# A change to a kernel

A Trainium2 kernel in raw Bass. Each change is traced through the code before it is run; then its result is given, and at the end why.

## The inputs

From the reference program:

~~~python
D_MODEL = 1024
BATCH = 1
SEQ = 1024
DEPTH = 1
GRID_W = 64
CTX_LEN = 256
EPS = 1e-6
GLA_HEADS = 4
GLA_DK = D_MODEL // 16
GLA_DV = D_MODEL // 8
GLA_QK = GLA_HEADS * GLA_DK
GLA_V = GLA_HEADS * GLA_DV
GLA_RANK = 16
GLA_TAU = 16.0
GLA_CHUNK = 16
GDN_HEADS = 4
GDN_DK = D_MODEL // 8
GDN_DV = D_MODEL // 8
GDN_QK = GDN_HEADS * GDN_DK
GDN_V = GDN_HEADS * GDN_DV
GDN_CONV_DIM = 2 * GDN_QK + GDN_V
CONV_W = 3
GDN_CHUNK = 64
D_MIX = GLA_V + GDN_V
D_FF = 4 * D_MODEL
PROJ_WIDTHS = (GLA_QK, GLA_QK, GLA_V, GLA_V, GLA_RANK, GDN_CONV_DIM, GDN_V, 2 * GDN_HEADS, 2 * GDN_HEADS)
PROJ_DIM = GLA_QK * 2 + GLA_V * 2 + GLA_RANK + GDN_CONV_DIM + GDN_V + 4 * GDN_HEADS
kernel_name = "hybrid_gla_gdn_prefix_dit"
_drawn_inputs = setup_inputs
def setup_inputs(seed: int = 0) -> dict:
    key = jax.random.key(seed)
    ks = jax.random.split(key, 20)
    f32 = jnp.float32
    def nrm(k, shape, scale):
        return jax.random.normal(k, shape, f32) * scale
    x = nrm(ks[0], (BATCH, SEQ, D_MODEL), 1.0)
    c = nrm(ks[1], (BATCH, D_MODEL), 1.0)
    ctx = nrm(ks[2], (BATCH, CTX_LEN, D_MODEL), 1.0)
    c_ctx = nrm(ks[3], (D_MODEL,), 1.0)
    w_ada = nrm(ks[4], (DEPTH, D_MODEL, 6 * D_MODEL), 0.5 * D_MODEL ** -0.5)
    b_ada = nrm(ks[5], (DEPTH, 6 * D_MODEL), 0.01)
    norm1_g = 1.0 + nrm(ks[6], (DEPTH, D_MODEL), 0.02)
    norm2_g = 1.0 + nrm(ks[7], (DEPTH, D_MODEL), 0.02)
    w_in = nrm(ks[8], (DEPTH, D_MODEL, PROJ_DIM), D_MODEL ** -0.5)
    gla_w_lr = nrm(ks[9], (DEPTH, 2, GLA_RANK, GLA_QK), GLA_RANK ** -0.5)
    gla_b_lr = nrm(ks[10], (DEPTH, 2, GLA_QK), 0.1)
    gdn_conv_w = nrm(ks[11], (DEPTH, CONV_W, GDN_CONV_DIM), CONV_W ** -0.5)
    gdn_a_log = jnp.log(jax.random.uniform(ks[12], (DEPTH, 2, GDN_HEADS), f32, 1.0, 16.0))
    dt = jnp.exp(jax.random.uniform(ks[13], (DEPTH, 2, GDN_HEADS), f32, math.log(1e-3), math.log(1e-1)))
    gdn_dt_bias = dt + jnp.log(-jnp.expm1(-dt))
    gla_norm_g = 1.0 + nrm(ks[14], (DEPTH, GLA_DV), 0.02)
    gdn_norm_g = 1.0 + nrm(ks[15], (DEPTH, GDN_DV), 0.02)
    w_out = nrm(ks[16], (DEPTH, D_MIX, D_MODEL), D_MIX ** -0.5)
    w_ff1 = nrm(ks[17], (DEPTH, D_MODEL, D_FF), D_MODEL ** -0.5)
    w_ff2 = nrm(ks[18], (DEPTH, D_FF, D_MODEL), D_FF ** -0.5)
    final_norm_g = 1.0 + nrm(ks[19], (D_MODEL,), 0.02)
    return {"x": x, "c": c, "ctx": ctx, "c_ctx": c_ctx, "w_ada": w_ada, "b_ada": b_ada,
            "norm1_g": norm1_g, "norm2_g": norm2_g, "w_in": w_in, "gla_w_lr": gla_w_lr,
            "gla_b_lr": gla_b_lr, "gdn_conv_w": gdn_conv_w, "gdn_a_log": gdn_a_log,
            "gdn_dt_bias": gdn_dt_bias, "gla_norm_g": gla_norm_g, "gdn_norm_g": gdn_norm_g,
            "w_out": w_out, "w_ff1": w_ff1, "w_ff2": w_ff2, "final_norm_g": final_norm_g}
def setup_inputs(seed=0):
    import zlib
    import numpy as np
    out = dict(_drawn_inputs(seed))
    spreads = {}
    factors = {'ctx': 3.652,
     'c_ctx': 5.712,
     'b_ada': 3.335,
     'norm1_g': 7.681,
     'norm2_g': 19.709,
     'gla_b_lr': 8.0,
     'gla_norm_g': 29.598,
     'gdn_norm_g': 29.979,
     'final_norm_g': 8.16}
    for name, (base, spread) in spreads.items():
        noise = np.random.default_rng([zlib.crc32(name.encode()), seed]).standard_normal(out[name].shape)
        drawn = base * np.exp(spread * noise) if base else spread * noise
        out[name] = __import__('jax').numpy.asarray(drawn.astype(out[name].dtype))
    for name, factor in factors.items():
        out[name] = (out[name] * factor).astype(out[name].dtype)
    return out
~~~

## The kernel

This version passes the check below. Parts that the changes do not touch are left out, as marked.

~~~python
from contextlib import ExitStack
import numpy as np
import concourse.bass as bass
from concourse import mybir
F32 = mybir.dt.float32
F32R = mybir.dt.float32r
ALU = mybir.AluOpType
ACT = mybir.ActivationFunctionType
AX = mybir.AxisListType
P = 128
D = 1024
KT = D // P
NLAT, NCTX = 1024, 256
NTOK = NLAT + NCTX
TL, TC = NLAT // P, NCTX // P
NT = TL + TC
C = 64
# ... lines 18 to 22 left out
RANK = 16
LEVELS = 6
# ... lines 25 to 27 left out
GLA_SCALE = (QK_A // NH) ** -0.5
# ... lines 29 to 33 left out
class Alloc:
    def __init__(self, nc, ctx, tag=""):
        self.nc, self.ctx, self.tag, self.sems = nc, ctx, tag, []
    def sb(self, name, shape, dt=F32):
        return self.ctx.enter_context(self.nc.sbuf_tensor(name, shape, dt))
    def ps(self, name, shape, dt=F32):
        return self.ctx.enter_context(self.nc.psum_tensor(name, shape, dt))
    def sem(self, name):
        if not self.sems:
            self.ctx.callback(self.clear_sems)
        self.sems.append(self.nc.alloc_semaphore(name=self.tag + name))
        return self.sems[-1]
# ... lines 46 to 56 left out
def modulate_phase(nc, A, K, S):
    with ExitStack() as ctx:
# ... lines 59 to 61 left out
        TOGETHER = ((0, 1), (1, 1), (2, 2), (4, 2), (6, 2), (8, 2))
# ... lines 63 to 70 left out
        rows = m.sb("rows", [P, P])
# ... lines 72 to 84 left out
        pad_done, wpad_done, c_silu = m.sem("pad_done"), m.sem("wpad_done"), m.sem("c_silu")
# ... lines 86 to 112 left out
        def _(sp):
# ... lines 114 to 146 left out
        def _(act):
# ... lines 148 to 223 left out
        def _(dve):
# ... lines 225 to 230 left out
            def diagonal(r):
                t0, n = TOGETHER[r]
# ... lines 233 to 317 left out
        def _(pool):
# ... lines 319 to 321 left out
        def _(pe):
# ... lines 323 to 375 left out
def project_phase(nc, A, K, S):
    with ExitStack() as ctx:
        m = Alloc(nc, ctx, "proj_")
        W = 256
        UNITS = [("small", 0, 48, 0),
# ... lines 381 to 383 left out
                 ("ka", OFF_KA, W, 0), ("qa", OFF_QA, W, 0),
                 ("va", OFF_VA, W, 0), ("va", OFF_VA + W, W, 2),
                 ("gate", OFF_GA, W, 0), ("gate", OFF_GA + W, W, 1),
# ... lines 387 to 393 stand in the diff
        wlo = m.sb("wlo", [P, 2, KT, W], F32R)
        room = m.sb("room", [P, 11520])
        tok_sb = room[:, :2560].rearrange("p (x t n) -> p x t n", x=2, n=P)
# ... lines 397 to 412 stand in the diff
        za = m.sb("za", [P, NT, 8])
        zb = m.sb("zb", [P, NT, 8])
        zc = m.sb("zc", [P, NT, 8])
        ps_main = m.ps("ps_main", [P, 3, 512])
        ps_sq = m.ps("ps_sq", [P, 3, 512])
        ps_tr = m.ps("ps_tr", [P, 2, 512])
        ld_w = [m.sem("ld_w0"), m.sem("ld_w1")]
        ld_s = m.sem("ld_s")
        hi_done, lo_done = m.sem("p_hi_done"), m.sem("p_lo_done")
        main_ready, main_out = m.sem("main_ready"), m.sem("main_out")
        conv_done, z_done, sq_done = m.sem("conv_done"), m.sem("z_done"), m.sem("sq_done")
        ss_ready, lnss_done, rs_done, n_done = m.sem("ss_ready"), m.sem("lnss_done"), m.sem("rs_done"), m.sem("n_done")
        tr_ready, tr_out = m.sem("tr_ready"), m.sem("tr_out")
        st_n = [m.sem("st_n0"), m.sem("st_n1")]
# ... lines 427 to 443 stand in the diff
        ld_sums, ab_kept, g_ready = m.sem("ld_sums"), m.sem("ab_kept"), m.sem("pg_ready")
        sm_act, sm_dve, row_ready, row_out, st_row = (
# ... lines 446 to 452 stand in the diff
            if kind == "small":
                for s in range(3):
                    outs.append((u, kind, 0, s))
            elif kind in ("k", "v", "q", "ka", "qa"):
# ... lines 457 to 471 stand in the diff
            out_by[u] = i + 1
        conv_tiles = [(u, j) for u, un in enumerate(UNITS) if un[0] in ("k", "v", "q") for j in range(2)]
        conv_no = {x: i for i, x in enumerate(conv_tiles)}
        kinds = [UNITS[u][0] for u, _ in conv_tiles]
        def n_norm(i):
            return sum(k != "v" for k in kinds[:i])
        def n_turn(i):
            return sum(k != "q" for k in kinds[:i])
# ... lines 480 to 500 stand in the diff
        def turned_store(i):
            u, j = conv_tiles[i]
            return (S["kt"] if kinds[i] == "k" else S["vt"]), UNITS[u][3] + j
        @block.sync
        def _(sp):
            wv = A["w_in"].rearrange("(k p) n -> p k n", p=P)
            def load_unit(u):
                kind, col, width, _ = UNITS[u]
                if u >= 3:
                    sp.wait_ge(lo_done, u - 2)
                sp.dma_start(raw[:, u % 2], wv[:, :, col:col + width]).then_inc(ld_w[u % 2], 16)
# ... lines 512 to 519 stand in the diff
                sp.dma_start(late[g % NL].rearrange("p (k n) -> p k n", n=P), av[:, :, c0:c0 + P]).then_inc(ld_a[g % NL], 16)
            load_unit(1)
            sp.dma_start(wlr[0:RANK, :], A["gla_w_lr"].rearrange("z r n -> r z n")).then_inc(ld_s, 16)
            sp.dma_start(wlr[RANK:RANK + 1, :], A["gla_b_lr"].rearrange("(a z) n -> a (z n)", a=1)).then_inc(ld_s, 16)
            sp.dma_start(alog[:], A["gdn_a_log"].rearrange("z h -> (z h)").partition_broadcast(P)).then_inc(ld_s, 16)
            sp.dma_start(dtb[:], A["gdn_dt_bias"].rearrange("z h -> (z h)").partition_broadcast(P)).then_inc(ld_s, 16)
            def load_sums():
                sp.wait_ge(main_ready, 3)
# ... lines 528 to 534 stand in the diff
                    dst = S["kin"][s:s + n]
                elif kind == QIN:
                    dst = S["qin"][t0:t0 + n]
                else:
# ... lines 539 to 545 stand in the diff
                sp.dma_start(S["gate"][t, :, 3 * W:4 * W], t_sb[:, nt % 4]).then_inc(st_g[t % 4], 16)
            load_unit(2)
# ... lines 548 to 575 stand in the diff
            pool.memset(raT[:], 1.0).then_inc(init_done, 1)
            pool.memset(restart[:], 1.0).then_inc(init_done, 1)
            pool.wait_ge(init_done, 3)
            pool.memset(restart[:].rearrange("p (x n) -> p x n", n=PW)[:, :, 0], 0.0).then_inc(init_done, 1)
            def store_norm(i):
# ... lines 581 to 584 left out
                dst = S["k"] if kinds[i] == "k" else S["q"]
                pool.dma_start(dst[TC:NT, :, head, :].rearrange("t p n -> p t n"),
                               n_sb[:, n % 2, :NLAT].rearrange("p (t n) -> p t n", n=P)).then_inc(st_n[n % 2], 16)
                if kinds[i] == "k":
                    pool.dma_start(dst[0:TC, :, head, :].rearrange("t p n -> p t n"),
                                   n_sb[:, n % 2, NLAT:].rearrange("p (t n) -> p t n", n=P)).then_inc(st_n[n % 2], 16)
            def store_turned(i):
                dst, head = turned_store(i)
# ... lines 593 to 611 left out
            for u, (kind, _, _, h0) in enumerate(UNITS):
                if kind in ("va", "gate"):
                    for t in range(TL if kind == "gate" else NT):
# ... lines 615 to 621 left out
                        dst = (S["va"][pos_of(t), :, h0 * P:h0 * P + W] if kind == "va"
# ... lines 623 to 634 left out
        def _(act):
            table = [None]
            def log_exp():
                if table[0] != "log_exp":
                    act.preload_act_table_set("natural_log_exp_and_others")
                table[0] = "log_exp"
# ... lines 641 to 662 left out
            def finish_norm(i):
# ... lines 664 to 668 left out
                log_exp()
                act.wait_ge(ss_ready, k + 1)
                act.activation(sq_sb[:, :n], ps_sq[:, :, :].rearrange("p s n -> p (s n)")[:, :n], ACT.Ln,
                               bias=eps[:]).then_inc(lnss_done, 1)
                act.wait_ge(lnss_done, k + 1)
                act.activation(sq_sb[:, :n], sq_sb[:, :n], ACT.Exp, scale=-0.5).then_inc(rs_done, 1)
# ... lines 675 to 697 stand in the diff
                for z in range(2):
                    act.activation(K.ga_a[:, s:s + 2 * n, z].rearrange("p (t c) a -> p t a c", c=2),
                                   view(cs, 4 * n * PW * z + C, [[4 * PW, n], [2 * PW, 2], [PW, 2]]),
                                   ACT.Exp, scale=GLA_DECAY).then_inc(rate_out, 1)
            for i, (u, kind, j, s) in enumerate(outs):
                act.wait_ge(main_ready, i + 1)
                if kind == "small":
                    t0, n = SEG[s]
                    act.activation(raT[0:RANK, t0:t0 + n], ps_main[0:RANK, i % 3, :n], ACT.Copy).then_inc(rt_out, 1)
                    act.activation(raT[32:48, t0:t0 + n], ps_main[32:48, i % 3, :n], ACT.Copy).then_inc(main_out, 1)
                    if s == 2:
                        log_exp()
                        act.wait_ge(ab_turned, 1)
                        act.activation(small[:].rearrange("p t n -> p (t n)"), ps_sq[:, 0, :NT * 16], ACT.Copy).then_inc(ab_out, 1)
                        act.wait_ge(ab_dve, 1)
                        act.activation(zb[:], za[:], ACT.Abs).then_inc(ab_act, 1)
                        act.activation(nea[:], alog[:], ACT.Exp).then_inc(ab_act, 1)
                        act.wait_ge(ab_act, 2)
                        act.activation(zb[:], zb[:], ACT.Exp, scale=-1.0).then_inc(ab_act, 1)
# ... lines 717 to 734 stand in the diff
                    if s == 0 and cn >= 1:
                        act.wait_ge(conv_done, cn)
                    act.activation(u_sb[:, t0:t0 + n], ps_main[:, i % 3, :n], ACT.Copy).then_inc(main_out, 1)
# ... lines 738 to 741 left out
                elif kind in ("ka", "qa"):
                    t0, n = SEG[s]
# ... lines 744 to 746 left out
                    act.activation(qk[:, t0 // P:(t0 + n) // P, 0 if kind == "qa" else 1, j],
                                   ps_main[:, i % 3, :n].rearrange("p (t n) -> p t n", n=P), ACT.Copy,
                                   scale=(GLA_SCALE if kind == "qa" else 1.0)).then_inc(main_out, 1)
                    if kind == "ka" and j == 0 and s == 0:
                        finish_norm(len(conv_tiles) - 1)
                else:
# ... lines 753 to 758 left out
                    act.activation(t_sb[:, nt % 4], ps_main[:, i % 3, :W],
                                   ACT.Silu if kind == "gate" else ACT.Copy).then_inc(main_out, 1)
                    nt += 1
                    if (u, j) == (VA, 3):
# ... lines 763 to 765 left out
                        act.activation(K.gcol, sums(0), ACT.Copy).then_inc(sm_act, 1)
                        act.activation(K.sm[:, :, :, 2], sums(1), ACT.Exp).then_inc(sm_act, 1)
                        act.activation(K.sm[:, :, :, 3], sums(0), ACT.Copy).then_inc(sm_act, 1)
                        act.activation(K.egc, sums(0), ACT.Exp).then_inc(sm_act, 1)
                        act.activation(K.aB.rearrange("p c d t h -> p (c d t h)"), ps_tr[:, 0, 160:320], ACT.Exp).then_inc(sm_act, 1)
                    if (u, j) == (VA + 1, 3):
# ... lines 772 to 783 stand in the diff
        def _(dve):
            step = [0]
            def then_step(ins):
# ... lines 787 to 789 left out
            def split(u):
                dve.wait_ge(hi_done, u)
                w = UNITS[u][2]
                dve.tensor_tensor(wlo[:, u % 2, :, :w], raw[:, u % 2, :, :w], whi[:, u % 2, :, :w].bitcast(F32),
                                  ALU.subtract).then_inc(lo_done, 1)
# ... lines 795 to 834 left out
            def turn_out(cn, groups):
# ... lines 836 to 840 left out
                for r in groups:
                    t0, n = TURNS[r]
# ... lines 843 to 849 left out
            dve.tensor_tensor(za[:], small[:, :, 0:8], dtb[:].unsqueeze(1).broadcast_to([P, NT, 8]),
                              ALU.add).then_inc(ab_dve, 1)
# ... lines 852 to 854 left out
            then_step(dve.scalar_tensor_tensor(za[:], za[:], -1.0, nea[:].unsqueeze(1).broadcast_to([P, NT, 8]),
                                               ALU.mult, ALU.mult))
# ... lines 857 to 859 left out
            dve.wait_ge(ab_act, 5)
            then_step(dve.tensor_scalar(zc[:], zc[:], 1.0, None, ALU.add))
            then_step(dve.reciprocal(zc[:], zc[:]))
# ... lines 863 to 900 stand in the diff
                else:
                    by = qk[:, t0:t0 + n].rearrange("p t z a n -> p z t (a n)")
                dve.tensor_tensor(w, w, by, ALU.mult).then_inc(wt_done, 1)
            def token_scales():
                half = lambda c: slice(c * C, (c + 1) * C)
# ... lines 906 to 908 left out
                dve.scalar_tensor_tensor(K.sm[:, :, :, 0], K.egc, -1.0, K.beta[:], ALU.mult, ALU.mult).then_inc(sm_dve, 1)
                dve.wait_ge(sm_dve, 2)
                for n in range(2):
                    dve.tensor_copy(K.smn[half(n), n], K.sm[half(n), 0])
                    for s in range(NT):
# ... lines 914 to 941 stand in the diff
                    if cn >= 1:
                        norm(cn - 1)
                    turn_out(cn - 2, (2,))
                if kind == "ka" and j == 0 and s == 0:
# ... lines 946 to 955 stand in the diff
                    split(u + 1)
            dve.wait_ge(sel_done, NLATE)
            dve.tensor_copy(K.mod[:, 32:40, 1], K.cols[:, 56:64])
            dve.tensor_tensor(K.mod[:, 16:48, 0], ps_sq[:, 1, :NLATE], K.cols[:, 16:48], ALU.add)
        @block.tensor
        def _(pe):
            def late_columns(g):
                pe.wait_ge(ld_a[g % NL], 16 * (g // NL + 1))
                if g == 0:
                    pe.wait_ge(lnss_done, 8)
                if g >= 2:
                    pe.wait_ge(ar_out, g - 1)
                w = late[g % NL].rearrange("p (k n) -> p k n", n=P)
                for k in range(KT):
# ... lines 970 to 975 stand in the diff
            def turn_small():
                pe.wait_ge(main_out, 3)
                for t in range(NT):
                    last = pe.transpose(ps_sq[:, 0, t * 16:(t + 1) * 16], raT[32:48, t * P:(t + 1) * P], K.ident[32:48, 32:48])
# ... lines 980 to 997 left out
            def sums(cn):
# ... lines 999 to 1006 left out
                for s in range(2 if kinds[cn] == "q" else 3):
                    t0, n = SEG[s]
                    last = pe.matmul(ps_sq[:, s, :n], K.ones[:], sq_sb[:, t0:t0 + n], start=True, stop=True)
                last.then_inc(ss_ready, 1)
            def turn(cn, groups):
# ... lines 1012 to 1014 left out
                if kinds[cn] == "k":
                    pe.wait_ge(n_done, n_norm(cn) + 1)
                    src = n_sb[:, n_norm(cn) % 2]
                else:
                    pe.wait_ge(z_done, cn + 1)
                    src = z_sb[:, cn % 2]
                for r in groups:
                    t0, n = TURNS[r]
# ... lines 1023 to 1025 left out
                    for i in range(n):
                        last = pe.transpose(ps_tr[:, f % 2, i * P:(i + 1) * P], src[:, (t0 + i) * P:(t0 + i + 1) * P],
                                            K.ident[:])
                    last.then_inc(tr_ready, 1)
            for i, (u, kind, j, s) in enumerate(outs):
                b, width = u % 2, UNITS[u][2]
                if u:
# ... lines 1033 to 1046 stand in the diff
                                   K.hhi[:, k, t0:t0 + n], K.hlo[:, k, t0:t0 + n], k == 0, k == KT - 1)
                    last.then_inc(main_ready, 1)
                elif kind in ("va", "gate"):
                    ts = slice(j * P, (j + 1) * P)
                    if (u, j) == (VA, 0):
                        running_sums()
                    if (u, j) == (VA + 1, 0):
# ... lines 1054 to 1057 left out
                    last.then_inc(main_ready, 1)
# ... lines 1059 to 1063 left out
                else:
                    t0, n = SEG[s]
                    cs = slice(j * P, (j + 1) * P)
                    for k in range(KT):
                        last = mm3(pe, ps_main[:, i % 3, :n], whi[:, b, k, cs], wlo[:, b, k, cs],
                                   K.hhi[:, k, t0:t0 + n], K.hlo[:, k, t0:t0 + n], k == 0, k == KT - 1)
                    last.then_inc(main_ready, 1)
                    cn = conv_no.get((u, j), len(conv_tiles) if (kind, j) == ("ka", 0) else 0)
                    last_s = 1 if kind == "q" else 2
                    if kind == "k" and cn == 0 and s == 0:
                        turn_small()
                    if cn >= 1 and s == (0 if kind == "ka" else 1):
# ... lines 1076 to 1081 stand in the diff
    with ExitStack() as ctx:
        m = Alloc(nc, ctx, "mix_")
        R2 = range(2)
        lev_m, inc_m, str_m = m.sb("lev_m", [P, 2, LEVELS, C]), m.sb("inc_m", [P, 2, C]), m.sb("str_m", [P, 2, C])
        eye, smask = m.sb("eye", [P, C]), m.sb("smask", [P, LEVELS + 1, C])
# ... lines 1087 to 1112 left out
        ld_lev, ld_inc, ld_sel, init_done = m.sem("ld_lev"), m.sem("ld_inc"), m.sem("ld_smask"), m.sem("mx_init")
# ... lines 1114 to 1138 left out
        def part(d, n):
# ... lines 1140 to 1148 left out
        def view(t, off, dims):
            base = t[:]
            return bass.AP(base.tensor, base.offset + off, [base.ap[0]] + dims)
        block = ctx.enter_context(nc.Block())
        @block.sync
        def _(sp):
# ... lines 1155 to 1244 left out
        def _(pool):
            pool.memset(st[:], 0.0).then_inc(init_done, 1)
            def weigh(s):
                pool.wait_ge(ld_rows, 128 * (s + 1))
                if s == 0:
                    pool.wait_ge(ld_inc, 32)
                pool.tensor_tensor(bbc[:], bbc[:], str_m[:].unsqueeze(2).broadcast_to([P, 2, NH, C]),
                                   ALU.mult).then_inc(bm_done, 1)
                pool.wait_ge(bm_done, s + 1)
                pool.wait_ge(e_done, s + 1)
                pool.tensor_tensor(bbc[:], ebc[:], bbc[:], ALU.mult).then_inc(eb_done, 1)
                if lat(s):
                    pool.wait_ge(eb_done, s + 1)
                    pool.tensor_tensor(ebc[:], ebc[:], inc_m[:].unsqueeze(2).broadcast_to([P, 2, NH, C]),
                                       ALU.mult).then_inc(em_done, 1)
# ... lines 1260 to 1283 left out
        def _(act):
# ... lines 1285 to 1362 left out
        def _(dve):
# ... lines 1364 to 1411 left out
            def accumulate(s, g):
                to = atg[:].rearrange("p (a x) j -> p x a j", x=2)
# ... lines 1414 to 1430 left out
            def advance(s):
                for c in R2:
# ... lines 1433 to 1437 left out
                    to = 2 * s + c
# ... lines 1439 to 1441 left out
            def context_back(i):
                to = 2 * TC - 2 - i
# ... lines 1444 to 1487 left out
        def _(pe):
# ... lines 1489 to 1697 left out
def merge_phase(nc, A, K, S):
    with ExitStack() as ctx:
# ... lines 1700 to 1726 left out
        def _(sp):
# ... lines 1728 to 1731 left out
            def gate(t):
                if t >= 2:
                    sp.wait_ge(gated, t - 1)
                sp.dma_start(gates[:, t % 2], S["gate"][tile(t)]).then_inc(ld_gates[t % 2], 16)
# ... lines 1736 to 1766 left out
        def _(pool):
# ... lines 1768 to 1770 left out
            def gate(t):
# ... lines 1772 to 1782 left out
        def _(act):
# ... lines 1784 to 1846 left out
        def _(dve):
# ... lines 1848 to 1850 left out
            def output(t, i):
                cs = slice(i * 512, (i + 1) * 512)
# ... lines 1853 to 1866 left out
            def scale(t):
# ... lines 1868 to 1929 left out
        def _(pe):
# ... lines 1931 to 1966 left out
            def product(t, i, ks):
                cs = slice(i * 512, (i + 1) * 512)
# ... lines 1969 to 1994 left out
def mlp_phase(nc, A, K, S, out):
    PAIRS = FF // (2 * P)
    GP = 4
# ... lines 1998 to 2004 left out
    at = {x: n for n, x in enumerate(hidden)}
# ... lines 2006 to 2730 left out
def hybrid_block(nc, A, out):
# ... lines 2732 to 2735 left out
    S = {n: nc.dram_tensor("s_" + n, s, F32, kind=SCRATCH).ap() for n, s in dram.items()}
# ... lines 2737 to 2790 left out
~~~

## The check

Each version is built for the chip and then run in the instruction-level simulator with its race detector on. The run must end, and the outputs must be finite and agree with the reference within bounds. A version can fail by a data race, a semaphore race, a deadlock, NaN or inf, wrong values, a read of memory that it has not written, or a refusal by the build. The simulator fills memory that was never written with NaN and refuses most reads of bytes that still belong to an earlier tile. The race detector takes semaphore waits and drains, with what follows from them, as order. Queue order serves between TensorE's matmuls and transposes, except in the row-tile case below; on another engine it does not order a compute instruction's write after an earlier compute instruction's read, whatever the distance. It also counts as data races, when nothing orders them, two engines on one PSUM bank and 32-partition quadrant, reads included; two matmuls from different row tiles of one tiling mode into one bank and quadrant; and two Pool instructions in which different Q7 cores both read or both write the same 16 partitions, the cores being counted from each operand's start partition. A wait on an engine's compute instruction covers its earlier compute instructions. Most reads of SBUF or PSUM bytes last written under another tensor's name are refused, padding included.

## Change 1, to the kernel above

~~~diff
--- before.py
+++ after.py
@@ -387,7 +387,7 @@
                  ("gate", OFF_GB, W, 2), ("gate", OFF_GB + W, W, 3)]
         NU = len(UNITS)
         VA = [un[0] for un in UNITS].index("va")
-        LRSEG = (0, 2, 1)
+        LRSEG = (2, 0, 1)
         PW = C + 1
         raw = m.sb("raw", [P, 2, KT, W])
         whi = m.sb("whi", [P, 2, KT, W], F32R)
@@ -397,16 +397,16 @@
         u_sb, y_sb, sq_sb = (room[:, 2560 + NTOK * i:2560 + NTOK * (i + 1)] for i in range(3))
         z_sb, n_sb = (room[:, 6400 + 2560 * i:8960 + 2560 * i].rearrange("p (x n) -> p x n", x=2) for i in range(2))
         qk = room[:, :5120].rearrange("p (t z a n) -> p t z a n", t=NT, z=2, a=2)
-        cs_lat, cs_ctx = room[:, 5120:7200], m.sb("cs_ctx", [P, 1040])[:]
-        slots = [room[:, 7200 + 2048 * i:9248 + 2048 * i] for i in range(2)]
+        cs_ctx = m.sb("cs_ctx", [P, 1040])[:]
+        cs_of = [room[:, 5120:7200], room[:, 7200:9280], cs_ctx]
+        slots = [room[:, x:x + 1024] for x in (9280, 10304, 0)]
         restart = m.sb("restart", [P, 2 * PW])
         t_sb = m.sb("t_sb", [P, 4, W])
         small = m.sb("small", [P, NT, 16])
         eps = m.sb("eps", [P, 1])
         wlr = m.sb("wlr", [RANK + 1, 512])
         raT = m.sb("raT", [48, NTOK])
-        lr_e = m.sb("lr_e", [P, 512])
-        lr_x = m.sb("lr_x", [P, 512])
+        lr_e = m.sb("lr_e", [P, 2, 512])
         alog = m.sb("alog", [P, 8])
         dtb = m.sb("dtb", [P, 8])
         nea = m.sb("nea", [P, 8])
@@ -427,17 +427,18 @@
         st_tok, st_qk = [m.sem("st_tok0"), m.sem("st_tok1")], m.sem("st_qk")
         pad_done = m.sem("pad_done")
         cs_done, df_done, ex_done, wt_done, rate_out = (m.sem(n) for n in ("cs_done", "df_done", "ex_done", "wt_done", "rate_out"))
-        st_w = [m.sem(f"st_w{i}") for i in range(2)]
+        st_w = [m.sem(f"st_w{i}") for i in range(3)]
         st_t = [m.sem(f"st_t{i}") for i in range(4)]
         conv_step = m.sem("conv_step")
         init_done, rt_out, ab_turned, ab_out = m.sem("init_done"), m.sem("rt_out"), m.sem("ab_turned"), m.sem("ab_out")
-        lr_abs, lr_exp, lr_ln, lr_done = m.sem("lr_abs"), m.sem("lr_exp"), m.sem("lr_ln"), m.sem("lr_done")
+        lr_ready, lr_abs, lr_exp, lr_ln, lr_done = (m.sem(n) for n in ("lr_ready", "lr_abs", "lr_exp", "lr_ln", "lr_done"))
         ab_act, ab_dve = m.sem("ab_act"), m.sem("ab_dve")
         SEG = [(0, 512), (512, 512), (1024, 256)]
         LATE0 = 2 * D
         NLATE = (NADA - LATE0) // P
-        arow = lr_x[:, :2 * P].rearrange("p (x n) -> p x n", n=P)
-        late = [room[:, x:x + KT * P] for x in (0, KT * P, 4 * KT * P)]
+        sum_m = m.sb("sum_m", [P, 3, 2, P])
+        arow = sum_m[:, 1:3].rearrange("p x d n -> p (x d n)")[:, 2 * P:4 * P].rearrange("p (x n) -> p x n", n=P)
+        late = [cs_ctx[:, :KT * P], lr_e[:].rearrange("p x n -> p (x n)"), room[:, 4 * KT * P:5 * KT * P]]
         NL = len(late)
         ld_a = [m.sem(f"ld_a{i}") for i in range(NL)]
         ar_ready, ar_out, sel_done = m.sem("ar_ready"), m.sem("ar_out"), m.sem("sel_done")
@@ -446,7 +447,6 @@
             m.sem("psm_act"), m.sem("psm_dve"), m.sem("row_ready"), m.sem("row_out"), m.sem("st_row"))
         st_g = [m.sem(f"st_g{i}") for i in range(4)]
         LAST_GATE = NU - 1
-        sum_m = m.sb("sum_m", [P, 3, 2, P])
         rowt = sum_m[:80].rearrange("p x d n -> p (x d n)")[:, :3 * P]
         outs = []
         for u, (kind, _, width, h0) in enumerate(UNITS):
@@ -457,15 +457,9 @@
                 for j in range(2):
                     for s in range(2 if kind in ("q", "qa") else 3):
                         outs.append((u, kind, j, s))
-                        if kind == "qa":
-                            outs.append((u, "lr", 2 * j + s, 0))
             else:
                 for t in range(TL if kind == "gate" else NT):
                     outs.append((u, kind, t, 0))
-                    if u == VA and t < 4:
-                        outs.append((u, "lr", 4 + t, 0))
-                    if u == VA + 1 and t >= 6:
-                        outs.append((u, "lr", 2 + t, 0))
         out_by = {}
         for i, (u, kind, j, _) in enumerate(outs):
             out_by[(u, kind, j)] = i + 1
@@ -480,21 +474,32 @@
         NSTORES = 2 * NT + 4 * TL
         NTR = 3
         TURNS = ((0, 4), (4, 4), (8, 2))
-        PART = ((0, 4), (4, 4), (8, 2))
+        PART = ((0, 2), (2, 2), (4, 2), (6, 2), (8, 2))
+        CTX = 4
         KIN, QIN = LEVELS, LEVELS + 1
-        KINDS = [KIN, QIN] + list(range(LEVELS))
-        ITEMS = [(0, kind) for kind in KINDS] + [(2, KIN)] + [(1, kind) for kind in KINDS]
-        def place(n):
-            if n < 2 * NT:
-                return VA + n // NT, n % NT
-            return VA + 2 + (n - 2 * NT) // TL, (n - 2 * NT) % TL
-        starts = [1 + 2 * i for i in range(9)] + [20 + 2 * i for i in range(8)]
-        SUMS_AT = {place(n): i for i, n in enumerate(starts)}
-        WEIGH_AT = {place(n + 1): i for i, n in enumerate(starts)}
+        REST = [QIN] + list(range(LEVELS))
+        ITEMS = ([(CTX, KIN), (0, KIN), (1, KIN)] + [(x, kind) for x in (0, 1) for kind in REST]
+                 + [(x, kind) for x in (2, 3) for kind in [KIN] + REST])
+        SLOT = [i % 2 if i < 12 else i % 3 for i in range(len(ITEMS))]
+        uses = lambda i: SLOT[:i].count(SLOT[i])
+        def tick(u, kind, j, s):
+            if kind in ("ka", "qa"):
+                return 3 * j + s if kind == "ka" else 6 + 2 * j + s
+            if kind in ("va", "gate"):
+                return 10 + NT * (u - VA) + j if kind == "va" else 10 + 2 * NT + TL * (u - VA - 2) + j
+            return -1
+        starts = [6, 7, 8] + [10 + 8 * i // 5 for i in range(len(ITEMS) - 3)]
+        SUMS_AT = {n: i for i, n in enumerate(starts)}
+        WEIGH_AT = {n + 1: i for i, n in enumerate(starts)}
+        GATE0 = 10 + 2 * NT
+        def rates_at(n):
+            return (2 * n - 6, 2 * n - 5) if 3 <= n < 9 else ()
         def item(i):
             part, kind = ITEMS[i]
             t0, n = PART[part]
-            return t0, n, kind, slots[i % 2][:, :512 * n], (cs_ctx if part == 2 else cs_lat), 4 * n
+            cs = cs_of[2 if part == CTX else part // 2]
+            off, z = (0, 8 * PW) if part == CTX else (8 * PW * (part % 2), 16 * PW)
+            return t0, n, kind, slots[SLOT[i]], cs, off, z
         def view(t, off, dims):
             return bass.AP(t.tensor, t.offset + off, [t.ap[0]] + dims)
         block = ctx.enter_context(nc.Block())
@@ -512,8 +517,9 @@
             av = A["w_ada"].rearrange("(p k) n -> p k n", k=KT)
             def load_late(g):
                 if g < NL:
-                    sp.wait_ge(wt_done, 8 if g < 2 else 9)
-                    sp.wait_ge(st_qk, 16)
+                    sp.wait_ge(wt_done, 1)
+                    sp.wait_ge(lr_done, 12)
+                    sp.wait_ge(rate_out, 2)
                 else:
                     sp.wait_ge(ar_ready, g - NL + 1)
                 c0 = LATE0 + g * P
@@ -528,7 +534,7 @@
                 for x, n in enumerate(("k_tri", "k_trix", "k_chunk")):
                     sp.dma_start(sum_m[:, x], A[n]).then_inc(ld_sums, 16)
             def store_item(i):
-                t0, n, kind, w, _, _ = item(i)
+                t0, n, kind, w, _, _, _ = item(i)
                 sp.wait_ge(wt_done, i + 1)
                 if kind == KIN:
                     s = pos_of(t0)
@@ -539,7 +545,7 @@
                     dst = S["wl"][t0:t0 + n, :, kind]
                 w = w.rearrange("p (z t n) -> p z t n", z=2, t=n)
                 for z in range(2):
-                    sp.dma_start(dst[:, :, z].rearrange("t p a n -> p t (a n)"), w[:, z]).then_inc(st_w[i % 2], 16)
+                    sp.dma_start(dst[:, :, z].rearrange("t p a n -> p t (a n)"), w[:, z]).then_inc(st_w[SLOT[i]], 16)
             def store_gate(t):
                 sp.wait_ge(main_out, out_by[(LAST_GATE, "gate", t)])
                 nt = NSTORES - TL + t
@@ -548,28 +554,34 @@
             load_sums()
             for u in range(3, NU):
                 load_unit(u)
-                if u == NU - 3:
-                    for i in range(4):
+                if u == VA + 2:
+                    for i in range(3):
                         store_item(i)
-                if u == NU - 2:
-                    for i in range(4, 8):
+                if u == VA + 3:
+                    for i in range(3, 9):
                         store_item(i)
-                    load_late(0)
-                    load_late(1)
-                    store_item(8)
-                    load_late(2)
+                if u == VA + 4:
+                    for i in range(9, 11):
+                        store_item(i)
+                    for g in range(NL):
+                        load_late(g)
+                    for i in range(11, 15):
+                        store_item(i)
+            done = 15
             for g in range(NL, NLATE):
                 load_late(g)
-                if g % 2 == 0 and 9 <= 7 + g // 2 < len(ITEMS):
-                    store_item(7 + g // 2)
+                for i in range(done, len(ITEMS)):
+                    if starts[i] + 1 - GATE0 <= g - NL:
+                        store_item(i)
+                        done = i + 1
                 if g - 4 >= NLATE - TL:
                     store_gate(g - 4 - NLATE + TL)
             for t in range(TL - 4, TL):
                 store_gate(t)
             for i in range(4):
                 sp.wait_ge(st_g[i], 32)
-            for i in range(2):
-                sp.wait_ge(st_w[i], 32 * ((len(ITEMS) + 1 - i) // 2))
+            for i in range(3):
+                sp.wait_ge(st_w[i], 32 * SLOT.count(i))
         @block.gpsimd
         def _(pool):
             pool.memset(eps[:], EPS).then_inc(init_done, 1)
@@ -675,23 +687,34 @@
             act.wait_ge(init_done, 2)
             split(1)
             nt = 0
+            def rates(j):
+                n, b = SEG[LRSEG[j // 4]][1], j % 2
+                log_exp()
+                act.wait_ge(lr_ready, j + 1)
+                if j >= 2:
+                    act.wait_ge(lr_done, j - 1)
+                act.activation(lr_e[:, b, :n], ps_sq[:, j % 3, :n], ACT.Abs).then_inc(lr_abs, 1)
+                act.wait_ge(lr_abs, j + 1)
+                act.activation(lr_e[:, b, :n], lr_e[:, b, :n], ACT.Exp, scale=-1.0).then_inc(lr_exp, 1)
+                act.wait_ge(lr_exp, j + 1)
+                act.activation(lr_e[:, b, :n], lr_e[:, b, :n], ACT.Ln, bias=1.0).then_inc(lr_ln, 1)
             def weight_exp(i):
-                t0, n, kind, w, cs, nc_ = item(i)
+                t0, n, kind, w, cs, off, z = item(i)
                 log_exp()
                 act.wait_ge(df_done, i + 1)
                 if kind < KIN:
                     act.activation(w, w, ACT.Exp, scale=GLA_DECAY).then_inc(ex_done, 1)
                     return
                 mine, half_ = (0, 1) if kind == KIN else (1, 0)
-                rows = lambda z: w[:, C * nc_ * z:C * nc_ * (z + 1)].rearrange("p (x n) -> p x n", n=C)
-                direct = view(cs, PW * nc_ if kind == KIN else 1, [[PW, nc_], [1, C]])
+                rows = lambda x: w[:, 512 * x:512 * x + 512].rearrange("p (x n) -> p x n", n=C)
+                direct = view(cs, off + (z if kind == KIN else 1), [[PW, 8], [1, C]])
                 act.activation(rows(mine), rows(mine), ACT.Exp, scale=GLA_DECAY)
                 act.activation(rows(half_), direct, ACT.Exp, scale=GLA_DECAY).then_inc(ex_done, 1)
-            def chunk_rates(part):
-                t0, n = PART[part]
-                cs = cs_ctx if part == 2 else cs_lat
+            def chunk_rates(x):
+                t0, n = ((0, 4), (4, 4), (8, 2))[x]
+                cs = cs_of[x]
                 log_exp()
-                act.wait_ge(cs_done, (1, 3, 2)[part])
+                act.wait_ge(cs_done, 3)
                 act.wait_ge(sm_dve, 2)
                 act.wait_ge(row_ready, 1)
                 s = 2 * pos_of(t0)
@@ -717,18 +740,6 @@
                         act.wait_ge(ab_act, 3)
                         act.activation(zb[:], zb[:], ACT.Ln, bias=1.0).then_inc(ab_act, 1)
                         act.activation(zc[:], small[:, :, 8:16], ACT.Exp, scale=-1.0).then_inc(ab_act, 1)
-                elif kind == "lr":
-                    n = SEG[LRSEG[j // 4]][1]
-                    if j:
-                        act.wait_ge(lr_done, j)
-                    act.activation(lr_x[:, :n], ps_main[:, i % 3, :n], ACT.Copy).then_inc(main_out, 1)
-                    log_exp()
-                    act.wait_ge(main_out, i + 1)
-                    act.activation(lr_e[:, :n], lr_x[:, :n], ACT.Abs).then_inc(lr_abs, 1)
-                    act.wait_ge(lr_abs, j + 1)
-                    act.activation(lr_e[:, :n], lr_e[:, :n], ACT.Exp, scale=-1.0).then_inc(lr_exp, 1)
-                    act.wait_ge(lr_exp, j + 1)
-                    act.activation(lr_e[:, :n], lr_e[:, :n], ACT.Ln, bias=1.0).then_inc(lr_ln, 1)
                 elif kind in ("k", "v", "q"):
                     cn = conv_no[(u, j)]
                     t0, n = SEG[s]
@@ -772,12 +783,13 @@
                         act.wait_ge(row_ready, 1)
                         act.activation(rowt, ps_tr[:80, 1, :3 * P], ACT.Copy).then_inc(row_out, 1)
                     if (u, j) == (VA + 1, 4):
-                        chunk_rates(0)
-                        chunk_rates(2)
-                    if (u, j) == (VA + 2, 0):
-                        chunk_rates(1)
-                    if (u, j) in SUMS_AT:
-                        weight_exp(SUMS_AT[(u, j)])
+                        for x in (2, 0, 1):
+                            chunk_rates(x)
+                n = tick(u, kind, j, s)
+                for x in rates_at(n):
+                    rates(x)
+                if n in SUMS_AT:
+                    weight_exp(SUMS_AT[n])
                 if u >= 1 and i + 1 == out_by[u - 1] + 1 and u + 1 < NU:
                     split(u + 1)
         @block.vector
@@ -863,38 +875,56 @@
             for t in range(NT):
                 last = dve.tensor_copy(K.beta[:, :, pos_of(t), :], zc[:, t, :].rearrange("p (z h) -> p z h", z=2))
             last.then_inc(ab_kept, 1)
-            def decay_sums(part):
-                cs = cs_ctx if part == 2 else cs_lat
-                if part == 0:
-                    dve.wait_ge(init_done, 4)
-                dve.wait_ge(lr_done, (4, 12, 8)[part])
-                for x in range(4 * PART[part][1]):
-                    at = slice(2 * PW * x, 2 * PW * (x + 1))
-                    last = dve.tensor_tensor_scan(cs[:, at], restart[:], cs[:, at], 0.0, ALU.mult, ALU.add)
-                last.then_inc(cs_done, 1)
+            def rates(j):
+                x = LRSEG[j // 4]
+                n, cs = SEG[x][1] // P, cs_of[x]
+                if j == 0:
+                    for b in range(2):
+                        dve.wait_ge(st_n[b], 4 * 16 + 2 * 16)
+                    dve.memset(view(room[:, 5120:9280], 0, [[PW, 64]]), 0.0).then_inc(pad_done, 1)
+                    dve.memset(view(cs_ctx, 0, [[PW, 16]]), 0.0).then_inc(pad_done, 1)
+                    dve.wait_ge(pad_done, 2)
+                dve.wait_ge(lr_ln, j + 1)
+                z, a = j % 4 // 2, j % 2
+                by_chunk = lambda x, c: x.rearrange("p (t c j) -> p t c j", t=n, c=2)[:, :, c]
+                for c in range(2):
+                    last = dve.scalar_tensor_tensor(view(cs, PW * (4 * n * z + 2 * a + c) + 1, [[4 * PW, n], [1, C]]),
+                                                    by_chunk(ps_sq[:, j % 3, :n * P], c), 0.0, by_chunk(lr_e[:, j % 2, :n * P], c),
+                                                    ALU.min, ALU.subtract)
+                last.then_inc(lr_done, 1)
+                if j % 4 == 3:
+                    dve.wait_ge(lr_done, j + 1)
+                    for x in range(4 * n):
+                        at = slice(2 * PW * x, 2 * PW * (x + 1))
+                        last = dve.tensor_tensor_scan(cs[:, at], restart[:], cs[:, at], 0.0, ALU.mult, ALU.add)
+                    last.then_inc(cs_done, 1)
             def weight_sums(i):
-                t0, n, kind, w, cs, nc_ = item(i)
-                if i >= 2:
-                    dve.wait_ge(st_w[i % 2], 32 * (i // 2))
-                dve.wait_ge(cs_done, 1 if i < 8 else 2 if i == 8 else 3)
-                z = PW * nc_
+                t0, n, kind, w, cs, off, z = item(i)
+                if uses(i):
+                    dve.wait_ge(st_w[SLOT[i]], 32 * uses(i))
+                elif SLOT[i] == 2:
+                    dve.wait_ge(wt_done, 10)
+                    dve.wait_ge(st_qk, 16)
+                dve.wait_ge(cs_done, 1 if i == 0 else 2 if ITEMS[i][0] < 2 else 3)
+                ahead, past, half_ = off, off + z, 8 * C
                 if kind >= KIN:
-                    src, to = (1, 0) if kind == KIN else (z, C * nc_)
-                    dve.tensor_tensor(view(w, to, [[C, nc_], [1, C]]), view(cs, src - src % PW + C, [[PW, nc_], [0, C]]),
-                                      view(cs, src, [[PW, nc_], [1, C]]), ALU.subtract).then_inc(df_done, 1)
+                    src, to = (ahead, 0) if kind == KIN else (past - 1, half_)
+                    ends = ahead if kind == KIN else past
+                    dve.tensor_tensor(view(w, to, [[C, 8], [1, C]]), view(cs, ends + C, [[PW, 8], [0, C]]),
+                                      view(cs, src + 1, [[PW, 8], [1, C]]), ALU.subtract).then_inc(df_done, 1)
                     return
                 h = 1 << kind
-                out_ = [[C, nc_], [2 * h, C // (2 * h)], [1, h]]
-                span, edge = [[PW, nc_], [2 * h, C // (2 * h)], [1, h]], [[PW, nc_], [2 * h, C // (2 * h)], [0, h]]
-                k = C * nc_
-                dve.tensor_tensor(view(w, 0, out_), view(cs, z + h, edge), view(cs, z, span), ALU.subtract)
-                dve.tensor_tensor(view(w, h, out_), view(cs, h + 1, span), view(cs, h, edge), ALU.subtract)
-                dve.tensor_tensor(view(w, k, out_), view(cs, h, edge), view(cs, 1, span), ALU.subtract)
-                dve.tensor_tensor(view(w, k + h, out_), view(cs, z + h, span), view(cs, z + h, edge),
+                out_ = [[C, 8], [2 * h, C // (2 * h)], [1, h]]
+                span, edge = [[PW, 8], [2 * h, C // (2 * h)], [1, h]], [[PW, 8], [2 * h, C // (2 * h)], [0, h]]
+                dve.tensor_tensor(view(w, 0, out_), view(cs, past + h, edge), view(cs, past, span), ALU.subtract)
+                dve.tensor_tensor(view(w, h, out_), view(cs, ahead + h + 1, span), view(cs, ahead + h, edge), ALU.subtract)
+                dve.tensor_tensor(view(w, half_, out_), view(cs, ahead + h, edge), view(cs, ahead + 1, span), ALU.subtract)
+                dve.tensor_tensor(view(w, half_ + h, out_), view(cs, past + h, span), view(cs, past + h, edge),
                                   ALU.subtract).then_inc(df_done, 1)
             def weigh(i):
-                t0, n, kind, w, _, _ = item(i)
+                t0, n, kind, w, _, _, _ = item(i)
                 dve.wait_ge(ex_done, i + 1)
+                dve.wait_ge(main_out, out_by[VA - 2] if kind == KIN else out_by[VA - 1])
                 w = w.rearrange("p (z t n) -> p z t n", z=2, t=n)
                 if kind >= KIN:
                     by = qk[:, t0:t0 + n, 1 if kind == KIN else 0].rearrange("p t a n -> p t (a n)").unsqueeze(1).broadcast_to([P, 2, n, 2 * P])
@@ -914,28 +944,7 @@
                         back = 11 - s if s >= TC else 1 - s
                         dve.tensor_copy(K.smn[half(1 - n), n, s], K.sm[half(1 - n), 1, back])
             for i, (u, kind, j, s) in enumerate(outs):
-                if kind == "lr":
-                    dve.wait_ge(lr_ln, j + 1)
-                    part = LRSEG[j // 4]
-                    n = PART[part][1]
-                    cs = cs_ctx if part == 2 else cs_lat
-                    if j == 0:
-                        for b in range(2):
-                            dve.wait_ge(st_n[b], 4 * 16 + 2 * 16)
-                        dve.memset(view(cs_lat, 0, [[PW, 32]]), 0.0).then_inc(pad_done, 1)
-                        dve.memset(view(cs_ctx, 0, [[PW, 16]]), 0.0).then_inc(pad_done, 1)
-                        dve.wait_ge(pad_done, 2)
-                    if j == 8:
-                        dve.wait_ge(rate_out, 4)
-                    z, a = j % 4 // 2, j % 2
-                    by_chunk = lambda x, c: x[:, :n * P].rearrange("p (t c j) -> p t c j", t=n, c=2)[:, :, c]
-                    for c in range(2):
-                        last = dve.scalar_tensor_tensor(view(cs, PW * (4 * n * z + 2 * a + c) + 1, [[4 * PW, n], [1, C]]),
-                                                        by_chunk(lr_x, c), 0.0, by_chunk(lr_e, c), ALU.min, ALU.subtract)
-                    last.then_inc(lr_done, 1)
-                    if j % 4 == 3:
-                        decay_sums(part)
-                if (u, j) in conv_no and kind != "lr" and i + 1 == out_by[(u, kind, j)]:
+                if (u, j) in conv_no and i + 1 == out_by[(u, kind, j)]:
                     cn = conv_no[(u, j)]
                     turn_out(cn - 2, (0, 1))
                     conv(cn)
@@ -946,10 +955,13 @@
                     norm(len(conv_tiles) - 1)
                 if (u, kind, j) == (VA, "va", 6):
                     token_scales()
-                if (u, j) in WEIGH_AT and kind != "lr":
-                    weigh(WEIGH_AT[(u, j)])
-                if (u, j) in SUMS_AT and kind != "lr":
-                    weight_sums(SUMS_AT[(u, j)])
+                n = tick(u, kind, j, s)
+                for x in rates_at(n):
+                    rates(x)
+                if n in WEIGH_AT:
+                    weigh(WEIGH_AT[n])
+                if n in SUMS_AT:
+                    weight_sums(SUMS_AT[n])
                 if kind == "gate":
                     late_out((u - NU + 4) * TL + j)
                 if u >= 1 and i + 1 == out_by[u - 1] + 1 and u + 1 < NU:
@@ -970,6 +982,16 @@
                     q = slice(32 * (k % 4), 32 * (k % 4) + 32)
                     last = pe.matmul(ps_sq[q, 2 * (g % 2), :P], K.csil[:, k, :], w[:, k, :], start=(k < 4), stop=(k >= 4))
                 last.then_inc(ar_ready, 1)
+            def rates(j):
+                if j == 0:
+                    pe.wait_ge(rt_out, 3)
+                    pe.wait_ge(ld_s, 64)
+                    pe.wait_ge(lnss_done, 8)
+                if j >= 3:
+                    pe.wait_ge(lr_done, j - 2)
+                t0, n = SEG[LRSEG[j // 4]]
+                pe.matmul(ps_sq[:, j % 3, :n], wlr[:, j % 4 * P:(j % 4 + 1) * P], raT[0:RANK + 1, t0:t0 + n], start=True,
+                          stop=True).then_inc(lr_ready, 1)
             def late_turn(g):
                 pe.wait_ge(ar_out, g + 1)
                 pe.matmul(ps_sq[:, 1, g:g + 1], arow[:, g % 2], K.sel[:, 8:9], start=True, stop=True).then_inc(sel_done, 1)
@@ -1033,14 +1055,7 @@
                     pe.wait_ge(lo_done, u)
                 if i >= 3:
                     pe.wait_ge(main_out, i - 2)
-                if kind == "lr":
-                    if j == 0:
-                        pe.wait_ge(rt_out, 3)
-                        pe.wait_ge(ld_s, 64)
-                    t0, n = SEG[LRSEG[j // 4]]
-                    pe.matmul(ps_main[:, i % 3, :n], wlr[:, j % 4 * P:(j % 4 + 1) * P], raT[0:RANK + 1, t0:t0 + n], start=True,
-                              stop=True).then_inc(main_ready, 1)
-                elif kind == "small":
+                if kind == "small":
                     t0, n = SEG[s]
                     for k in range(KT):
                         last = mm3(pe, ps_main[:width, i % 3, :n], K.ws_hi[:, k], K.ws_lo[:, k],
@@ -1076,6 +1091,8 @@
                         sums(cn - 1)
                     if kind in ("k", "v", "q") and s >= last_s - 1:
                         turn(cn - 2, (0, 1) if s < last_s else (2,))
+                    for x in rates_at(tick(u, kind, j, s)):
+                        rates(x)
             late_turn(NLATE - 1)
 def mix_phase(nc, A, K, S):
     LAST = LEVELS - 1
~~~

### Trace

1. The hunks in order:
 - `LRSEG` becomes (2, 0, 1).
 - `room` is re-cut: `cs_of` is 5120:7200, 7200:9280 and `cs_ctx`; the slots are 1024 wide at 9280, 10304 and 0. `lr_x` goes and `lr_e` gets two halves.
 - There is a third `st_w` and a new `lr_ready`. `arow` moves into `sum_m`; `late` becomes `cs_ctx`, `lr_e` and room 4096:5120.
 - The "lr" entries leave `outs`. `PART`, `ITEMS`, `SLOT` and `tick` are new.
 - SP: `load_late` waits and store order change.
 - ACT: `rates`, `weight_exp` and `chunk_rates` change.
 - DVE: `rates` replaces `decay_sums`; `weight_sums` and `weigh` change.
 - PE: `rates` writes `ps_sq[:, j % 3]`.

2. Space: `lr_x` (2 KiB) goes and `lr_e` grows by 2 KiB; `room` is unchanged. The last slot ends at 11328 of 11520.

3. Schedule. `rates_at` gives j = 0,1 at tick 3 (ka j=1 s=0) through j = 10,11 at tick 8. All are ka or qa entries, so PE reaches them in its last branch. Segment 2 is scanned after j=3 (tick 4), segment 0 after j=7 (tick 6), segment 1 after j=11 (tick 8). Item 0 (CTX) is summed at tick 6 with `cs_done` 1; items 1 and 2 at ticks 7 and 8 with 2; later parts need 3. Each count matches its segment.

4. Do banks of `ps_sq` collide? PE j=0 waits `lnss_done` 8, so the Lns have read all three banks. PE j=3 waits `lr_done` 1, which follows ACT's Abs and DVE's read of j=0. ACT on bank j and DVE on bank j-1 differ. ACT overwrites half j%2 of `lr_e` after `wait_ge(lr_done, j - 1)`, so j-2 is consumed. Each `scalar_tensor_tensor` has one PSUM input and is legal. The late columns use banks 0 and 2 only after `ld_a`, whose load waits `lr_done` 12. No collision is left.

5. Are the earlier owners of room 5120:9280 finished at tick 3? `sq_sb`, `z_sb` and the start of `n_sb` lie there. DVE j=0 waits `st_n` 96 on both semaphores: two k norms with two DMAs each and two q norms with one each, 64 + 32. The last store follows `n_done` of the last norm, so DVE's own reads of z and sq are covered. The same waits cover slots at 9280 and 10304.

6. Geometry. Part 1: off 520, z 1040, eight rows of 65, ending at 2080. CTX: off 0, z 520, ending at 1040. `past - 1 + 1` is the old src z, `ends + C` the old end column, and `half_` is 512. The level formulas match term by term, so values are preserved.

7. Slots. Items 0 to 11 alternate, then i % 3. Item 12 in slot 0 has `uses` 6 and waits 192; item 13 in slot 1 waits 192; item 14 is slot 2's first use. Slot 2 covers `qk` tiles 0 and 1; part 0 ends with item 9, so `wt_done` 10 covers the reads of them by `weigh`; DVE also waits for `st_qk` 16. Final waits are 32 times `SLOT.count(i)`, two DMAs per item.

8. Can SP lock? Items 0–2 are stored after `load_unit(VA + 2)`, released by the split at tick 6. Items 3–8 follow the split at tick 10. `load_unit(VA + 4)` needs the split at tick 20; item 11 at tick 22 needs only item 9 stored. The late loads wait `rate_out` 2, given at ACT tick 24; item 13 at tick 26 needs item 11, stored after that. Item 18 (tick 34) needs item 15, stored after `late_columns` 0. The last item starts at 56 and has 57 - 30 = 27, allowed at g = 30. Every trip advances.

9. Late buffers. `cs_ctx` has its two ACT `rate_out` increments, CTX first, and `wt_done` 1 follows item 0. `lr_e` has `lr_done` 12. Room 4096:5120 is `qk` tiles 8 and 9; item 0 has read them. The old `st_qk` wait is gone here; the DMA that raises it is left out, though qa exists only for latent tiles 0–7. `arow` is the x = 2 part of `sum_m`, apart from `rowt`'s first 384 columns. No fault follows from the printed lines.

10. Among the waits of the removed "lr" and `decay_sums` lines: `rate_out` 4 (no longer needed, as each segment has its buffer), ACT's `main_out`, `lr_ln` (kept), and from `decay_sums`: `if part == 0: dve.wait_ge(init_done, 4)`. What did the last guard? Pool writes `restart` with memset 1.0, waits `init_done` 3, then memsets column 0 of each 65 to 0.0 with the fourth increment. DVE reads `restart[:]` in every `tensor_tensor_scan`. In new `rates`, the waits before the first scan are `st_n`, `pad_done`, `lr_ln` and `lr_done`; none is `init_done`.

11. Does another path order it? ACT's printed wait is `init_done` 2, before the restart memsets, so through that wait `lr_ln` carries neither of them. `st_n` is raised by DMAs that Pool issues later in its queue. The Trainium skill's DMA page says a DMA's completion semaphore reports its own landed data; the GPSIMD page says completion gates what waits on that instruction's semaphore and that the next Pool instruction is not held back. A DMA's count is therefore not shown to be the fourth memset's completion. No printed DVE line waits `init_done` now; whether a left-out one does cannot be settled.

12. Forecast: PSUM sharing, slot reuse and store order close. The open place is the scan's read of `restart` against Pool's column memset, whose only printed wait was removed. If the detector lets Pool's DMA semaphore carry earlier Pool work, the version passes; otherwise it reports an unordered write and read in SBUF. Time separates the two widely, so values would stay right. A data race is the likelier first failure, with real doubt.

Verdict before the run: it fails with a data race (chance of passing: 46 in 100).

### Result

The version failed with a data race.

~~~text
RaceCondition: Single-core race (core 0)
READ(restart) without proper synchronization with prior op WRITE(restart) which is Pool instruction #10, but this READ is only synchronized with Pool instructions through #9.
Prior Instruction I-854 :  PL Memset wait:S[proj_init_done]>=3 out=[dt.float32@restart_set:[[130, 128], [65, 2]]] mode=Const constant=0  update:S[proj_init_done]++1
Current Instruction I-1890 : DVE TensorScalarPtr wait:S[proj_lr_done]>=4 out=[dt.float32@cs_ctx_set:[[1040, 128], [1, 130]]] in=[dt.float32@restart_set:[[130, 128], [1, 130]], 0, dt.float32@cs_ctx_set:[[1040, 128], [1, 130]]] op0=AluOpType.mult reverse0=False op1=AluOpType.add reverse1=False apply_transpose=False is_tensor_scalar_addr=False is_scalar_tensor_tensor=True is_tensor_tensor_scan=True negate_second_output=False 
~~~

## Trying a fix

Steps 10 and 11 found it. The WRITE, Pool instruction #10, is the column memset of `restart` that waits `proj_init_done` 3 and brings the fourth increment; the READ is the first `tensor_tensor_scan`, on `cs_ctx`, after `proj_lr_done` 4. DVE is ordered only through #9. The repair must restore the wait for `init_done` 4 before the first scan.

~~~diff
--- before.py
+++ after.py
@@ -894,4 +894,6 @@
                 last.then_inc(lr_done, 1)
                 if j % 4 == 3:
+                    if j == 3:
+                        dve.wait_ge(init_done, 4)
                     dve.wait_ge(lr_done, j + 1)
                     for x in range(4 * n):
~~~

DVE runs the scan of j = 3 first, so a wait for four `init_done` increments there orders every later scan after both memsets of `restart`. Pool gives the fourth increment before its stores and waits only for its own three, so no new deadlock arises. No semaphore or space is added. The remaining risk is a second fault behind this one, in the late loads, the slot reuse or left-out lines that touch the re-cut `room`. Chance of passing: 77 in 100.

The patched version passed the check.

The run confirms that the added wait closes the race and that no second fault shows behind it; the patched version was not run on a chip. The patch cures the fault: `dve.wait_ge(init_done, 4)` orders DVE after the column memset ahead of the first scan, and queue order keeps the later scans behind that wait. It gives up no part of the change.

## Why change 1 failed

The rule comes from the check's text: between instructions of two engines, order needs semaphore waits or drains, with what follows from them, that cover the producing instruction. Before the change, `decay_sums` held `if part == 0:` / `dve.wait_ge(init_done, 4)` ahead of its first scan, and that one wait covered every later scan. The credit for the Pool work before the column memset comes likely through Pool's own `init_done` 3 wait and its later `st_n` stores.

Whether the ordering is also missing on a chip is not settled here; the GPSIMD page of the Trainium skill says completion gates only what waits on the semaphore. The memset comes far earlier, so a stale read looks improbable, but no run settles it (not run). A stale 1.0 would carry sums across chunks: finite wrong values.

The trace in hindsight. The forecast of a data race was right, and by the real cause. Steps 10 and 11 decided it: the deleted `init_done` 4 wait was listed, and no other path was found that covers the fourth memset. The message settles the doubt left in steps 11 and 12: the `st_n` counts from Pool's stores do not carry the column memset, and no left-out DVE line ahead of that scan waits for it. Step 9's doubt about `st_qk` rested on a left-out DMA; the patched version keeps those lines and passes. Steps 3 to 8 found no fault, and that version, which differs only by the added wait, agrees.

To carry over. When a change deletes a helper and moves its instructions elsewhere, list every wait the helper held and find, for each operand that another engine writes, the wait or chain of waits that now covers the last write to it before the read. A later DMA's count from that engine did not serve here.
